# A change to a kernel

A Trainium2 kernel in raw Bass. Each change is traced through the code before it is run; then its result is given, and at the end why.

## The inputs

From the reference program:

~~~python
D_MODEL = 1024
BATCH = 1
SEQ = 1024
DEPTH = 1
N_META = 16
SSD_HEAD_DIM = 64
SSD_INNER = D_MODEL
SSD_HEADS = SSD_INNER // SSD_HEAD_DIM
SSD_GROUPS = 2
SSD_STATE = 128
SSD_CONV = 4
CHUNK = 128
SB_HEAD_DIM = 64
SB_WIDTH = D_MODEL
SB_HEADS = SB_WIDTH // SB_HEAD_DIM
Q_BLOCK = 128
MIX_WIDTH = SSD_INNER + SB_WIDTH
D_FF = 256 * ((8 * D_MODEL // 3 + 255) // 256)
FFN_CONV = 3
EPS = 1e-6
XBC_WIDTH = SSD_INNER + 2 * SSD_GROUPS * SSD_STATE
OFF_Z = 0
OFF_XBC = OFF_Z + SSD_INNER
OFF_DT = OFF_XBC + XBC_WIDTH
OFF_Q = OFF_DT + SSD_HEADS
OFF_K = OFF_Q + SB_WIDTH
OFF_V = OFF_K + SB_WIDTH
IN_COLS = OFF_V + SB_WIDTH
D_MIX = D_MODEL
NORM_EPS = 1e-6
GLA_HEADS = 4
GLA_DK = 64
GLA_DV = 128
GLA_KW = GLA_HEADS * GLA_DK
GLA_VW = GLA_HEADS * GLA_DV
GLA_GATE_RANK = 16
GLA_TAU = 16.0
GLA_CHUNK = 64
RWKV_HEAD = 64
RWKV_W = D_MIX - GLA_VW
RWKV_HEADS = RWKV_W // RWKV_HEAD
RWKV_DECAY_RANK = 64
RWKV_A_RANK = 64
RWKV_GN_EPS = 64e-5
GLA_IN = sum(GLA_SPLITS)
def setup_inputs(seed=0):
    out = dict(first_inputs(seed))
    for name, value in second_inputs(seed + 1).items():
        if name != "x":
            out[name + "_2"] = value
    return out
def setup_inputs(seed=0):
    import zlib
    import numpy as np
    out = dict(_drawn_inputs(seed))
    spreads = {}
    factors = {'ssd_conv_b': 5.757,
     'ffn_conv_b': 8.0,
     'gla_gate_bias_2': 5.15,
     'gla_norm_w_2': 4.399,
     'rwkv_w_up_2': 5.16,
     'rwkv_a0_2': 6.796,
     'rwkv_k_k_2': 15.944,
     'rwkv_k_a_2': 3.761,
     'rwkv_ln_w_2': 4.801,
     'rwkv_ln_b_2': 22.3}
    for name, (base, spread) in spreads.items():
        noise = np.random.default_rng([zlib.crc32(name.encode()), seed]).standard_normal(out[name].shape)
        drawn = base * np.exp(spread * noise) if base else spread * noise
        out[name] = __import__('jax').numpy.asarray(drawn.astype(out[name].dtype))
    for name, factor in factors.items():
        out[name] = (out[name] * factor).astype(out[name].dtype)
    return out
~~~

## The kernel

This version passes the check below. Parts that the changes do not touch are left out, as marked.

~~~python
from contextlib import ExitStack
import math
import concourse.bass as bass
# ... lines 4 to 9 stand in the diff
P = 128
D = 1024
DB = D // P
SEQ, META = 1024, 16
T = META + SEQ
BANK = 512
NT = 3
# ... lines 17 to 19 left out
TP = NCH * P
HD = 64
HEADS = 16
PAIRS = HEADS // 2
XBC_B = 12
CONV = 4
FFB = 22
# ... lines 27 to 32 stand in the diff
    _COLS[name] = (sum(v[1] for v in _COLS.values()), n)
for _name, _n in (("mix_pre_g", 8), ("ssd_norm_g", 8), ("sb_norm_g", 8), ("mix_post_g", 8), ("ffn_pre_g", 8),
                  ("ffn_post_g", 8), ("norm_w_2", 8), ("final_norm_w_2", 8), ("ssd_conv_w", XBC_B * CONV),
                  ("ssd_conv_b", XBC_B), ("ssd_d", PAIRS), ("ssd_dt_bias", 1), ("ssd_a_log", 1),
                  ("ffn_conv_w", FFB * 3), ("ffn_conv_b", FFB), ("gla_gate_bias_2", 2), ("gla_norm_w_2", 1),
                  ("rwkv_mu_2", 13), ("rwkv_w0_2", 4), ("rwkv_a0_2", 4), ("rwkv_k_k_2", 4), ("rwkv_k_a_2", 4),
                  ("rwkv_r_k_2", 4), ("rwkv_ln_w_2", 4), ("rwkv_ln_b_2", 4)):
# ... lines 40 to 43 left out
class Phase(ExitStack):
# ... lines 45 to 49 left out
    def semaphore(self, name):
        self.used.append(self.nc.alloc_semaphore(name=name))
        return self.used[-1]
    def clear(self):
        for sem in Phase.cleared:
            self.nc.release_semaphore(sem)
        for sem in self.used:
            self.nc.gpsimd.sem_clear(sem)
        Phase.cleared[:] = self.used
class Chain:
    def __init__(self, eng, sem, base=0, alone=None):
        self.eng, self.sem, self.base, self.n, self.alone = eng, sem, base, 0, alone
    def __call__(self, ins):
        self.n += 1
        ins.then_inc(self.sem, 1)
        if self.alone:
            lone_wait(self.alone, self.eng, self.sem, self.base + self.n)
        else:
            self.eng.wait_ge(self.sem, self.base + self.n)
# ... lines 69 to 71 left out
def col(S, name, i=0, n=1):
    at, _ = _COLS[name]
    return S.cols[:, at + i:at + i + n]
def dcol(S, name, b, per=1, j=0):
# ... lines 76 to 79 left out
def linear_buffers(nc, ctx, w, first, kb, tag, side="left", parts=1):
# ... lines 81 to 87 left out
    L.cut = ctx.semaphore(f"w_cut_{tag}")
    L.step = ctx.semaphore(f"w_cut_step_{tag}")
    L.products = ctx.semaphore(f"products_{tag}")
    L.emptied = ctx.semaphore(f"psum_emptied_{tag}")
# ... lines 92 to 96 left out
def stream_weights(sp, L, nb):
    if not L.fetched:
        fetch_first(sp, L)
    with sp.Fori(0, nb // SLOTS - 1) as i:
        for s in range(SLOTS):
            sp.wait_ge(L.cut, i * SLOTS + (s + 1))
            sp.dma_start(L.raw[:, s, :], L.w[bass.ds(i * SLOTS + (L.first + SLOTS + s), 1)]
                         .rearrange("a p n -> p (a n)")).then_inc(L.landed[s], 16)
    if nb % SLOTS:
        sp.wait_ge(L.cut, nb - SLOTS)
        sp.dma_start(L.raw[:, 0, :], L.w[L.first + nb - 1]).then_inc(L.landed[0], 16)
def cut_first(nc, S, pool, L, slots=SLOTS):
    for s in range(L.slots_cut, slots):
# ... lines 110 to 113 left out
        nc.gpsimd.tensor_tensor(L.lo[:, s, :], L.raw[:, s, :], L.hi[:, s, :], ALU.subtract).then_inc(L.cut, 1)
    L.slots_cut = slots
def cut_weights(nc, S, pool, L, nb):
    cut_first(nc, S, pool, L)
    def one(i, s):
# ... lines 119 to 123 left out
        nc.gpsimd.tensor_tensor(L.lo[:, s, :], L.raw[:, s, :], L.hi[:, s, :], ALU.subtract).then_inc(L.cut, 1)
# ... lines 125 to 129 left out
def products(nc, pe, L, xs, banks, first, nb, nt=NT, tb=TB, t0=0, after=None, ready=None):
    if first == 0:
        nc.tensor.sem_inc(L.products, SLOTS)
    def one(i, s, await_input=False):
        pe.wait_ge(L.emptied, i * SLOTS + (s + 1))
        for part in range(L.parts):
            w = s if L.parts == 1 else part
            pe.wait_ge(L.cut, (i * SLOTS + s) * L.parts + (part + 1))
# ... lines 138 to 175 left out
def norm_cut(nc, ctx, tag, src, g, kb, width, hi, lo, side="right"):
# ... lines 177 to 179 left out
    N.ysd, N.used, N.cut, N.cut_v = (ctx.semaphore(f"{n}_{tag}") for n in ("ys", "y_high", "y_cut", "y_cut_v"))
# ... lines 181 to 183 left out
def cut_by_scalar(nc, act, N):
    for k in range(N.kb):
        act.wait_ge(N.ysd, k + 1)
        nc.scalar.activation(N.hi[:, k, 0:N.width], N.y[k % len(N.y)], ACT.Copy).then_inc(N.used, 1)
def slot_used(dve, N, k):
# ... lines 189 to 191 left out
    elif b >= 0:
        dve.wait_ge(N.cut, sum(not by_vector(a) for a in range(b + 1)))
# ... lines 194 to 204 left out
def cut_by_pool(nc, pool, N):
    for k in range(N.kb):
        if not by_vector(k):
            pool.wait_ge(N.used, k + 1)
            nc.gpsimd.tensor_tensor(N.lo[:, k, 0:N.width], N.y[k % len(N.y)], N.hi[:, k, 0:N.width], ALU.subtract).then_inc(N.cut, 1)
def cut_ready(N, first=0):
    def ready(pe, k):
        if k >= first and by_vector(k - first):
            pe.wait_ge(N.cut_v, sum(by_vector(a) for a in range(k - first + 1)))
        elif k >= first:
            pe.wait_ge(N.cut, sum(not by_vector(a) for a in range(k - first + 1)))
    return ready
def norm_phase(nc, S, tag, src, g, kb, width, out, nt=NT, tb=TB, ahead=None, sync=None, extra=None, load=None, then=None):
    kind = out[0]
    with Phase(nc) as ctx:
# ... lines 220 to 223 left out
        sem = lambda n: ctx.semaphore(f"{n}_{tag}")
# ... lines 225 to 236 left out
        with nc.Block() as block:
            @block.scalar
            def _(act):
# ... lines 240 to 246 left out
                nc.scalar.activation(fm(rs[:, :], nt), ps, ACT.Ln, scale=1.0 / (kb * P), bias=S.eps[:, 0:1]).then_inc(log, 1)
                act.wait_ge(log, 1)
                nc.scalar.activation(rs[:, :], rs[:, :], ACT.Exp, scale=-0.5).then_inc(root, 1)
                if then:
# ... lines 251 to 259 left out
                    nc.scalar.activation(fm(then.rs[:, :], nt), S.ps[:, nt:2 * nt, 0:tb], ACT.Ln, scale=1.0 / (kb * P), bias=S.eps[:, 0:1]).then_inc(then_log, 1)
# ... lines 261 to 278 left out
            def _(dve):
                if load:
                    nc.vector.memset(load[0][:, :, T:TW], 0.0).then_inc(padded, 1)
# ... lines 282 to 287 left out
                if kind == "rs":
# ... lines 289 to 295 left out
                for k in range(kb):
                    if kind == "to":
# ... lines 298 to 306 left out
                    if kind == "add" and k >= 1 and by_vector(k - 1):
                        add(k - 1)
                if kind == "add":
                    add(kb - 1)
            if ahead or sync or load or kind == "to":
                @block.sync
                def _(sp):
                    if load:
                        for k in range(kb):
                            sp.dma_start(load[0][:, k, 0:T], load[1][:, k, :]).then_inc(landed[k], 16)
                    if ahead:
                        fetch_first(sp, ahead)
                    if kind == "to":
# ... lines 320 to 326 left out
            def _(pool):
# ... lines 328 to 331 left out
                if kind == "add":
# ... lines 333 to 337 left out
def constants_phase(nc, S, A):
    with Phase(nc) as ctx:
        sem = lambda n: ctx.semaphore(n)
        loaded, filled = sem("params_loaded"), sem("masks_filled")
        with nc.Block() as block:
            @block.sync
            def _(sp):
                sp.dma_start(S.cols[:, :], A["cols"]).then_inc(loaded, 16)
                sp.wait_ge(loaded, 16)
            @block.vector
            def _(dve):
                nc.vector.memset(S.ones[:, :], 1.0)
                nc.vector.memset(S.eps[:, :], EPS)
                nc.vector.memset(S.gn_eps[:, :], RWKV_GN_EPS)
            @block.gpsimd
            def _(pool):
                nc.gpsimd.memset(S.ident[:, :], 0.0).then_inc(filled, 1)
# ... lines 355 to 363 stand in the diff
                                        base=0, pattern=[[1, P]], channel_multiplier=-1)
def xbc_phase(nc, S, L, N, ahead):
    with Phase(nc) as ctx:
        raw = ctx.enter_context(nc.sbuf_tensor("xbc_raw", [P, SLOTS, CONV - 1 + TW], F32))
        acc = ctx.enter_context(nc.sbuf_tensor("xbc_acc", [P, SLOTS, TW], F32))
        sem = lambda n: ctx.semaphore(n)
        N.y = [raw[:, s, CONV - 1:] for s in range(SLOTS)] + [acc[:, s, :] for s in range(SLOTS)]
        zeroed, copied, conv, conv_step, silu = (sem(n) for n in ("conv_zeroed", "raw_copied", "conv_done", "conv_step", "silu_done"))
        with nc.Block() as block:
# ... lines 373 to 386 left out
            def _(act):
# ... lines 388 to 391 left out
                with act.Fori(0, XBC_B // SLOTS) as i:
                    for s in range(SLOTS):
                        act.wait_ge(L.products, done(L, i * SLOTS + s))
                        act.wait_ge(conv, i * SLOTS + (s + 1))
                        nc.scalar.activation(fm(raw[:, s, CONV - 1:]), psum_tn(S, s)[:, :, 0:TB], ACT.Copy,
                                             scale=1.0 / WSCALE).then_inc(copied, 1)
                        act.wait_ge(copied, i * SLOTS + (s + 1))
# ... lines 399 to 403 left out
            def _(dve):
# ... lines 405 to 408 left out
                with dve.Fori(0, XBC_B // SLOTS) as i:
                    for s in range(SLOTS):
                        b = i * SLOTS + s
                        step = Chain(dve, conv_step, b * (CONV - 1))
                        dve.wait_ge(copied, i * SLOTS + (s + 1))
# ... lines 414 to 423 left out
def z_dt_phase(nc, S, L):
    with Phase(nc) as ctx:
        NB = 9
        sem = lambda n: ctx.semaphore(n)
# ... lines 428 to 431 left out
        with nc.Block() as block:
# ... lines 433 to 443 left out
            def _(act):
                nc.scalar.sem_inc(L.emptied, SLOTS)
                nc.scalar.preload_act_table(ACT.Silu)
                with act.Fori(0, 4) as i:
                    for s in range(SLOTS):
                        act.wait_ge(L.products, done(L, i * SLOTS + s))
                        nc.scalar.activation(fm(blk(S.z[:, :, 0:TW], i * SLOTS + s)), psum_tn(S, s)[:, :, 0:TB], ACT.Silu,
                                             scale=1.0 / WSCALE).then_inc(L.emptied, 1)
# ... lines 452 to 457 left out
            def _(dve):
                step = Chain(dve, dts)
                nc.vector.memset(S.dt[:, :, T:TP], 0.0).then_inc(padded, 1)
# ... lines 461 to 467 left out
def ssd_phase(nc, S):
    QUADS, QH = 4, 4
    with Phase(nc) as ctx:
        sb = lambda n, shape: ctx.enter_context(nc.sbuf_tensor(n, shape, F32))
        sem = lambda n: ctx.semaphore(n)
# ... lines 473 to 504 left out
        with nc.Block() as block:
            @block.gpsimd
            def _(pool):
                nc.gpsimd.memset(state[:, :, :], 0.0).then_inc(s_state, 2)
                def fixed(c, s):
                    lone_wait(S, pool, s_diag, c * 2)
                    nc.gpsimd.tensor_copy(ch[:, s, :, :], S.xbc[:, :, bass.ds(c * P, P)]).then_inc(s_copied, 1)
# ... lines 512 to 514 left out
                def step(c, s, last_chunk):
                    if not last_chunk:
                        fixed_dt(c + 1, 1 - s)
                    lone_wait(S, pool, s_copied, c + 1)
# ... lines 519 to 532 left out
            def _(pe):
# ... lines 534 to 545 left out
                def rows(c, s, q):
# ... lines 547 to 556 left out
                def step(c, s, last_chunk):
                    seg = seg2[:, s, :, :]
                    pe.wait_ge(s_copied, c + 1)
# ... lines 560 to 600 left out
            def _(act):
                nc.scalar.sem_inc(s_seg, 2)
                nc.scalar.preload_act_table(ACT.Exp)
                def decays(c, s):
                    seg, ea = seg2[:, s, :, :], ea2[:, s, :, :]
                    for q in range(QUADS):
                        act.wait_ge(s_row, c * 4 + (q + 1))
                        rows = row_ps[q % 2].rearrange("p (a b n) -> p a b n", a=2, b=2)
# ... lines 609 to 620 left out
                        nc.scalar.activation(four, four, ACT.Exp, scale=-1.0).then_inc(s_exp, 1)
# ... lines 622 to 696 left out
QKV_B = 3 * PAIRS
NSTEP = 9
STEPS = PAIRS * NSTEP
LAG = 2
GROUPS = 3 * NT
class Step:
    def __init__(self, n):
        self.n, self.p, self.j = n, n // NSTEP, n % NSTEP
        self.rows = P if self.j else META
        self.keys = META + P * self.j
        self.wide = min(self.keys, SEQ)
        self.q0 = META + P * (self.j - 1) if self.j else 0
        self.k0 = SEQ - P * self.j
        self.slot = self.j % 3
    def cuts(self):
        return [(at, min(at + BANK, self.wide)) for at in range(0, self.wide, BANK)]
# ... lines 713 to 715 left out
ATT = [Step(n) for n in range(STEPS)]
def turns():
    out, count = {}, {"all": 0, "full": 0, "meta": 0, "pv": 0}
    for s in range(STEPS + LAG):
        mine = []
        if s < STEPS and ATT[s].j == 1:
            mine += [("v", ATT[s].p, i) for i in range(3)]
        if s >= LAG:
            mine += [("w", s - LAG, i) for i in range(1 + len(ATT[s - LAG].full()))]
        out[s] = []
        for kind, of, i in mine:
            r = Names()
            r.kind, r.of, r.i, r.at = kind, of, i, count["all"]
            count["all"] += 1
            if kind == "w":
                form = "full" if i else "meta"
                r.slot, r.form = count[form], form
                count[form] += 1
                r.pv = count["pv"]
                count["pv"] += 1
            out[s].append(r)
    return out
TURNS = turns()
LAST_TURN = {n: TURNS[n + LAG][-1].at for n in range(STEPS)}
PV_OF = {(r.form, r.slot): r.pv for s in TURNS for r in TURNS[s] if r.kind == "w"}
LAST_PV = {n: TURNS[n + LAG][-1].pv for n in range(STEPS)}
V_TURN = {p: max(r.at for r in TURNS[p * NSTEP + 1] if r.kind == "v") for p in range(PAIRS)}
def attention_phase(nc, S, L, N):
    WT = 3
# ... lines 745 to 760 stand in the diff
        z_more = flat[:, 2 * BANK:6 * BANK].rearrange("p (a n) -> p a n", a=2)[:, :, BANK:BANK + META]
        turn_ps = S.ps[:, 6, :]
        half = lambda a: slice(a * HD, (a + 1) * HD)
        o_ps = lambda n: S.ps[:, 7, 0:ATT[n].rows]
        with nc.Block() as block:
            @block.sync
            def _(sp):
                for b in range(SLOTS, QKV_B):
                    sp.wait_ge(L.cut, b - SLOTS + 1)
                    sp.dma_start(L.raw[:, b % SLOTS, :], L.w[L.first + b]).then_inc(L.landed[b % SLOTS], 16)
            @block.gpsimd
            def _(pool):
                def cut(b, part):
                    w = b % SLOTS
                    raw, hi, lo = L.raw[:, w, :], L.hi[:, w, :], L.lo[:, w, :]
                    if part == 0:
                        pool.wait_ge(L.landed[w], 16 * (b // SLOTS + 1))
                        nc.gpsimd.tensor_scalar(raw, raw, WSCALE, 1.0, ALU.mult, ALU.mult).then_inc(L.step, 1)
                    elif part == 1:
                        pool.wait_ge(L.step, 2 * b + 1)
                        pool.wait_ge(s_lin, NT * (b - SLOTS + 1))
                        nc.gpsimd.tensor_scalar(hi, raw, 1.0, 1.0, ALU.mult, ALU.mult).then_inc(L.step, 1)
# ... lines 783 to 819 stand in the diff
                    b, n = g // NT, g % NT
                    if k0 == 0:
                        pe.wait_ge(L.cut, b + 1)
                        if g >= 2:
                            pe.wait_ge(s_out, g - 1)
                    for kb in range(k0, k1):
                        hi, lo = (x[:, b % SLOTS, kb * P:(kb + 1) * P] for x in (L.hi, L.lo))
                        xhi, xlo = (x[:, kb, n * TB:(n + 1) * TB] for x in (S.xhi, S.xlo))
                        nc.tensor.matmul(lin_ps(g), hi, xhi, start=(kb == 0), stop=False)
                        nc.tensor.matmul(lin_ps(g), hi, xlo, start=False, stop=False)
                        last = nc.tensor.matmul(lin_ps(g), lo, xhi, start=False, stop=(kb == DB - 1))
                    if k0 < k1 == DB:
                        last.then_inc(s_lin, 1)
                def scores(n):
                    t = ATT[n]
                    if t.j == 0:
                        pe.wait_ge(s_out, GROUPS * t.p + 2 * NT)
                    pe.wait_ge(s_keep, 2 * n)
                    qs = [q[half(a), t.p % 2, t.q0:t.q0 + t.rows] for a in range(2)]
# ... lines 839 to 845 stand in the diff
                    last.then_inc(s_z, 1)
                def turn(r):
                    if r.at:
                        pe.wait_ge(s_copied, r.at)
                    if r.kind == "v":
# ... lines 851 to 866 stand in the diff
                    last.then_inc(s_turn, 1)
                def values(r):
                    t = ATT[r.of]
                    pe.wait_ge(s_copied, r.at + 1)
# ... lines 871 to 879 stand in the diff
                                                    start=False, stop=(m == t.j - 1), skip_group_check=True)
                    last.then_inc(s_pv, 1)
                for g in range(GROUPS):
                    linear(g, 0, DB)
                for s in range(STEPS + LAG):
                    if s < STEPS:
                        scores(s)
                    rounds, g = TURNS[s], s + GROUPS
                    for i, r in enumerate(rounds):
                        turn(r)
                        if g < QKV_B * NT:
                            linear(g, DB * i // len(rounds), DB * (i + 1) // len(rounds))
                        if i and rounds[i - 1].kind == "w":
                            values(rounds[i - 1])
                    if rounds and rounds[-1].kind == "w":
                        values(rounds[-1])
                    if not rounds and g < QKV_B * NT:
                        linear(g, 0, DB)
            @block.scalar
            def _(act):
                def place(g):
                    b, n = g // NT, g % NT
                    p, kind = b // 3, b % 3
                    w = min(TB, T - n * TB)
                    act.wait_ge(s_lin, g + 1)
                    if kind == 0:
                        if p >= 2:
                            act.wait_ge(s_z, NSTEP * (p - 1))
                        out = q[:, p % 2, n * TB:n * TB + w]
                    else:
                        if kind == 2 and p >= 1:
                            act.wait_ge(s_turn, V_TURN[p - 1] + 1)
# ... lines 912 to 917 stand in the diff
                    u = 2 * n + a
                    if i == 0:
                        act.wait_ge(s_z, n + 1)
                        if n >= 3:
                            act.wait_ge(s_turn, LAST_TURN[n - 3] + 1)
                    out, scale, done_ = ((beta[t.slot], 0.125, s_beta), (keep, -0.125, s_keep))[i % 2]
                    if i % 2 and u >= 2:
                        act.wait_ge(s_scan, u - 1)
                    if i == 3 and t.j == 3:
                        if t.p:
                            act.wait_ge(s_w, 2 * (n - 3))
                            act.wait_ge(s_turn, LAST_TURN[n - 4] + 1)
                        nc.scalar.activation(beta_more[:, :, :], z_more, ACT.Sigmoid, scale=0.125)
                        nc.scalar.activation(keep_more[:, :, :], z_more, ACT.Sigmoid, scale=-0.125).then_inc(s_more, 1)
                    nc.scalar.activation(out[0:t.rows, a, 0:t.wide], z_ps(a)[0:t.rows, 0:t.wide], ACT.Sigmoid, scale=scale).then_inc(done_, 1)
                def copy(r):
                    act.wait_ge(s_turn, r.at + 1)
# ... lines 935 to 948 stand in the diff
                        n = len(ATT[r.of].full()[r.i - 1])
                        out, of = wt[:, r.slot % WT, 0:n, :], turn_ps[:, 0:n * P].rearrange("p (a n) -> p a n", n=P)
                    nc.scalar.activation(out, of, ACT.Copy).then_inc(s_copied, 1)
                def store(n):
                    t = ATT[n]
                    act.wait_ge(s_pv, LAST_PV[n] + 1)
                    nc.scalar.activation(S.z[:, t.p, t.q0:t.q0 + t.rows], o_ps(n), ACT.Copy).then_inc(s_o, 1)
                nc.scalar.preload_act_table(ACT.Sigmoid)
                for j in range(DB):
                    act.wait_ge(N.ysd, j + 1)
                    nc.scalar.activation(N.hi[:, j, 0:N.width], N.y[j % len(N.y)], ACT.Copy).then_inc(N.used, 1)
                    place(j)
                place(DB)
                for s in range(STEPS + LAG):
                    rounds = TURNS[s]
                    for i in range(max(4, len(rounds))):
                        if s < STEPS and i < 4:
# ... lines 966 to 968 left out
                    if s + GROUPS < QKV_B * NT:
# ... lines 970 to 973 left out
            def _(dve):
                cut_by_vector(nc, S, dve, N)
                dve.wait_ge(N.used, N.kb)
                dve.wait_ge(N.cut_v, N.kb // 4)
                dve.wait_ge(N.cut, N.kb - N.kb // 4)
                nc.vector.memset(prod[:, :, 0:1], 1.0).then_inc(s_one, 1)
# ... lines 980 to 986 stand in the diff
                    if t.keys == t.wide:
                        x = keep[0:t.rows, a, 0:t.keys - 1]
                        nc.vector.tensor_tensor_scan(out[:, 1:t.keys], x, x, 1.0, ALU.mult, ALU.min).then_inc(s_scan, 1)
                        return
                    x, more = keep[:, a, 0:t.wide], keep_more[:, a, 0:META - 1]
                    nc.vector.tensor_tensor_scan(out[:, 1:t.wide + 1], x, x, 1.0, ALU.mult, ALU.min).then_inc(s_part, 1)
                    dve.wait_ge(s_more, t.p + 1)
                    dve.wait_ge(s_part, 2 * t.p + a + 1)
                    nc.vector.tensor_tensor_scan(out[:, t.wide + 1:t.keys], more, more, out[:, t.wide:t.wide + 1], ALU.mult, ALU.min).then_inc(s_scan, 1)
                for s in range(STEPS):
                    for a in range(2):
                        scan(s, a)
def linear_phase(nc, S, L, xs, nb, out, nt=NT, tb=TB, t0=0, plus=None, after=None, silu=None, norm=None, norm_from=0):
    banks = lambda s: S.ps[:, nt * s:nt * s + nt, :]
    with nc.Block() as block:
# ... lines 1002 to 1012 left out
        if plus is None:
            @block.scalar
            def _(act):
# ... lines 1016 to 1018 left out
                for first, end, func in ((0, nb if silu is None else silu, ACT.Copy), (silu, nb, ACT.Silu)):
# ... lines 1020 to 1022 left out
                    with act.Fori(first // SLOTS, end // SLOTS) as i:
                        for s in range(SLOTS):
                            act.wait_ge(L.products, done(L, i * SLOTS + s))
                            nc.scalar.activation(fm(blk(out, i * SLOTS + s), nt), banks(s)[:, :, 0:tb], func,
                                                 scale=1.0 / WSCALE).then_inc(L.emptied, 1)
# ... lines 1028 to 1034 left out
        else:
            @block.vector
            def _(dve):
                nc.vector.sem_inc(L.emptied, SLOTS)
                with dve.Fori(0, nb // SLOTS) as i:
                    for s in range(SLOTS):
                        dve.wait_ge(L.products, done(L, i * SLOTS + s))
                        nc.vector.scalar_tensor_tensor(fm(blk(out, i * SLOTS + s), nt), banks(s)[:, :, 0:tb], 1.0 / WSCALE,
                                                       fm(blk(plus, i * SLOTS + s), nt), ALU.mult, ALU.add).then_inc(L.emptied, 1)
FTAPS = 3
def ffn_up_phase(nc, S, L, N):
    with Phase(nc) as ctx:
        sb = lambda n: ctx.enter_context(nc.sbuf_tensor(n, [P, TW], F32))
        sem = lambda n: ctx.semaphore("ffn_" + n)
# ... lines 1049 to 1052 left out
        with nc.Block() as block:
# ... lines 1054 to 1064 left out
            def _(act):
# ... lines 1066 to 1069 left out
                with act.Fori(0, FFB) as i:
                    act.wait_ge(L.products, done(L, i * 2))
                    act.wait_ge(s_conv, i)
                    nc.scalar.activation(fm(raw[:, FTAPS - 1:]), psum_tn(S, 0)[:, :, 0:TB], ACT.Copy, scale=1.0 / WSCALE).then_inc(s_raw, 1)
# ... lines 1074 to 1078 left out
                    nc.scalar.activation(blk(S.fhi, i), f[:, :], ACT.Copy).then_inc(s_hi, 1)
# ... lines 1080 to 1101 left out
        sb = lambda n, shape, dt: ctx.enter_context(nc.sbuf_tensor(n, shape, dt))
        S.fhi, S.flo = sb("f_hi", [P, FFB, TW], F16), sb("f_lo", [P, FFB, TW], F16)
# ... lines 1104 to 1112 left out
SUB = 64
# ... lines 1114 to 1119 left out
RWKV_P = 4
# ... lines 1121 to 1128 left out
def second_masks(nc, S, pool, s_set):
    step = Chain(pool, s_set)
    step(nc.gpsimd.memset(S.same[:, :], 0.0))
    for a in range(2):
        half = slice(a * SUB, (a + 1) * SUB)
        nc.gpsimd.tensor_copy(S.incl[half, :], S.upper[half, half])
        nc.gpsimd.tensor_copy(S.excl[half, :], S.strict[half, half])
        last = nc.gpsimd.memset(S.same[half, half], 1.0)
# ... lines 1137 to 1141 left out
def second_in_phase(nc, S, A, L, N, W, D, plast, dec):
    with Phase(nc) as ctx:
        sem = lambda n: ctx.semaphore("si_" + n)
# ... lines 1145 to 1185 left out
        with nc.Block() as block:
            @block.sync
            def _(sp):
                sp.dma_start(up[:, :], A["decay_a_up"]).then_inc(s_up, 16)
                sp.dma_start(gate_up[:, :], A["gate_up"]).then_inc(s_up, 16)
                def park(b):
                    for kind, src, ready in ((KAP_KIND, kap, None), (BT_KIND, bt, (s_fin, b + 1)), (RT_KIND, ub(b, R_), (s_rv, 2 * b + 2)),
# ... lines 1193 to 1197 left out
                        sp.dma_start(D.units[:, :, kind, b, :].rearrange("c p t -> p c t"), src.rearrange("p (c t) -> p c t", t=P)).then_inc(s_parked[b], 16)
# ... lines 1199 to 1229 left out
            def _(pool):
# ... lines 1231 to 1240 left out
                def keys(b):
# ... lines 1242 to 1260 left out
            def _(pe):
# ... lines 1262 to 1299 left out
                def removal(b):
# ... lines 1301 to 1306 left out
                    for c in range(NUNIT):
                        for par in range(2):
                            for hh in range(2):
                                rows, cols = slice(hh * HD, (hh + 1) * HD), slice((2 * c + par) * SUB, (2 * c + par + 1) * SUB)
# ... lines 1311 to 1313 left out
                for i in range(SECOND_B):
                    linear(i)
                    b, kind = divmod(i - R0, 3)
# ... lines 1317 to 1432 left out
            def _(dve):
# ... lines 1434 to 1503 left out
                for n in range(1, HALF - 1):
                    w = HALF - 1 - n
                    part = tmp[:, 0:2 * n * w].rearrange("p (s j i) -> p s j i", s=2, j=n)
# ... lines 1507 to 1540 left out
def gla_units_phase(nc, S, u, qi, ki, kst, dec):
    H = GLA_HEADS
    with Phase(nc) as ctx:
        sb = lambda n, shape: ctx.enter_context(nc.sbuf_tensor("gu_" + n, shape, F32))
        sem = lambda n: ctx.semaphore("gu_" + n)
# ... lines 1546 to 1549 left out
        s_zero, s_in, s_tp, s_tok, s_a, s_am, s_ds, s_used, s_st, s_out = (sem(n) for n in (
# ... lines 1551 to 1553 left out
        half = lambda h: slice((h % 2) * HD, (h % 2 + 1) * HD)
# ... lines 1555 to 1652 left out
def gla_finish_phase(nc, S, u, mhi, mlo):
    H = GLA_HEADS
    with Phase(nc) as ctx:
        sb = lambda n: ctx.enter_context(nc.sbuf_tensor("gf_" + n, [P, 2, SEQ], F32))
        sem = lambda n: ctx.semaphore("gf_" + n)
# ... lines 1658 to 1701 left out
def rwkv_units_phase(nc, S, D, plast, yb):
    H = RWKV_H
    with Phase(nc) as ctx:
        sb = lambda n, shape: ctx.enter_context(nc.sbuf_tensor("ru_" + n, shape, F32))
        sem = lambda n: ctx.semaphore("ru_" + n)
# ... lines 1707 to 1728 left out
        half = lambda h: slice((h // RWKV_P) * HD, (h // RWKV_P + 1) * HD)
# ... lines 1730 to 1737 left out
        with nc.Block() as block:
# ... lines 1739 to 1892 left out
            def _(dve):
# ... lines 1894 to 1913 left out
                def keys(c):
                    dve.wait_ge(s_zt, c + 1)
                    dve.wait_ge(s_w, c)
# ... lines 1917 to 1947 left out
            def _(act):
                for c in range(-1, NUNIT):
                    now, ahead = c >= 0, c + 1 < NUNIT
                    n, s = c + 1, (c + 1) % 2
                    if ahead:
                        act.wait_ge(s_akm, n + 1)
                        nc.scalar.activation(aa[:, :, :].rearrange("p (a q) n -> p a q n", a=2), aa_ps, ACT.Copy).then_inc(s_aam, 1)
# ... lines 1955 to 1957 left out
                        nc.scalar.activation(tok[:, s, 1:3, :, :, :].rearrange("p j q a n -> p (j q a n)"), high_ps, ACT.Copy).then_inc(s_tokv, 1)
                        act.wait_ge(s_q, n + 1)
                        act.wait_ge(s_dx, n)
                        nc.scalar.activation(ay[:, :, :], bank(3)[:, 0:BANK // 2].rearrange("p (h n) -> p h n", h=H), ACT.Copy).then_inc(s_qm, 1)
                    if ahead:
                        act.wait_ge(s_w, n + 1)
                        nc.scalar.activation(nw[:, s, :, :, :].rearrange("p h a n -> p (h a n)"), low_ps, ACT.Copy, scale=-1.0).then_inc(s_nw, 1)
                    if now:
                        act.wait_ge(s_yd, c + 1)
                        nc.scalar.activation(yb[:, :, c * P:(c + 1) * P], y_ps.rearrange("p (q n) -> p q n", q=RWKV_P), ACT.Copy).then_inc(s_y, 1)
def rwkv_finish_phase(nc, S, dev, bonus, gate, mhi, mlo, ahead, fetched):
    with Phase(nc) as ctx:
        sb = lambda n, slots: ctx.enter_context(nc.sbuf_tensor("rf_" + n, [P, slots, SEQ], F32))
        sem = lambda n: ctx.semaphore("rf_" + n)
# ... lines 1972 to 1981 left out
        with nc.Block() as block:
            @block.scalar
            def _(act):
# ... lines 1985 to 1990 left out
                def high(b):
                    act.wait_ge(s_v, b * V + 3)
                    nc.scalar.activation(mhi[:, b + RWKV_P, :], dev[:, b, :], ACT.Copy).then_inc(s_hi, 1)
                def root(b):
# ... lines 1995 to 1997 left out
                    nc.scalar.activation(fm(rs[:, b % 2, :], 2), var[b % 2], ACT.Ln, scale=1.0 / HD, bias=S.gn_eps[:, 0:1]).then_inc(s_ln, 1)
                    act.wait_ge(s_ln, b + 1)
                    nc.scalar.activation(rs[:, b % 2, :], rs[:, b % 2, :], ACT.Exp, scale=-0.5).then_inc(s_rt, 1)
# ... lines 2001 to 2044 left out
def scratch(nc, name, shape, dt=F32):
    return nc.dram_tensor(name, shape, dt, kind="Internal").ap()
def second_layer(nc, S, A, out):
    h = S.h[:, :, META:T]
# ... lines 2049 to 2054 left out
    with Phase(nc) as ctx:
        sb = lambda e, n, shape, dt=F32, **kw: e.enter_context(nc.sbuf_tensor(n, shape, dt, **kw))
        S.same, S.incl2 = (sb(ctx, n, [P, P]) for n in ("same_chunk", "incl2"))
        S.incl, S.excl, S.eye2 = (sb(ctx, n, [P, SUB]) for n in ("incl", "excl", "eye2"))
        S.scan = sb(ctx, "scan_starts", [P, SEQ])
        plast, dec = sb(ctx, "rwkv_last", [P, RWKV_P, NSUB]), sb(ctx, "gla_dec", [P, 2, NSUB])
        s_set, s_parked, s_back, s_result = (ctx.semaphore(n) for n in ("masks_set", "h_parked", "parked_back", "result_out"))
        S.xhi, S.xlo = (sb(ctx, n, [P, DB, SEQ], F16, side="right") for n in ("second_x_hi", "second_x_lo"))
# ... lines 2063 to 2090 left out
        res = sb(ctx, "result_fm", [P, DB, SEQ])
        norm_phase(nc, S, "final", back, "final_norm_w_2", DB, SEQ, ("to", res, out, s_result), 2, BANK)
    S.free_h()
def persistent(nc, ctx, S):
    sb = lambda n, shape, dt=F32: ctx.enter_context(nc.sbuf_tensor(n, shape, dt))
    S.cols = sb("params", [P, NCOL])
    S.ones = sb("ones", [P, P])
# ... lines 2098 to 2105 stand in the diff
    with ExitStack() as ctx:
        S = Names()
        Phase.cleared.clear()
        persistent(nc, ctx, S)
        constants_phase(nc, S, A)
        with ExitStack() as mix:
            sb = lambda n, shape, dt=F32: mix.enter_context(nc.sbuf_tensor(n, shape, dt))
# ... lines 2113 to 2157 left out
def lay_out(inputs):
# ... lines 2159 to 2164 left out
    feature = lambda a: np.ascontiguousarray(a.reshape(-1, P).T)
# ... lines 2166 to 2217 left out
~~~

## The check

Each version is built for the chip and then run in the instruction-level simulator with its race detector on. The run must end, and the outputs must be finite and agree with the reference within bounds. A version can fail by a data race, a semaphore race, a deadlock, NaN or inf, wrong values, a read of memory that it has not written, or a refusal by the build. The simulator fills memory that was never written with NaN and refuses most reads of bytes that still belong to an earlier tile.

## Change 1, to the kernel above

~~~diff
--- before.py
+++ after.py
@@ -4,6 +4,7 @@
 from concourse import mybir
 F32 = mybir.dt.float32
 F16 = mybir.dt.float16
+BF16 = mybir.dt.bfloat16
 U32 = mybir.dt.uint32
 ALU = mybir.AluOpType
 ACT = mybir.ActivationFunctionType
@@ -27,6 +28,7 @@
 EPS = 1e-6
 RWKV_GN_EPS = 64e-5
 WSCALE = 64.0
+NEVER = -1e9
 SLOTS = 2
 _COLS = {}
 def _col(name, n):
@@ -355,9 +357,20 @@
                 nc.gpsimd.memset(S.upper[:, :], 1.0).then_inc(filled, 1)
                 pool.wait_ge(filled, 2)
                 nc.gpsimd.memset(S.strict[:, :], 1.0).then_inc(filled, 1)
-                pool.wait_ge(filled, 3)
+                nc.gpsimd.memset(S.one16[:, :], 0.0).then_inc(filled, 1)
+                nc.gpsimd.memset(S.never16[:, :], 0.0).then_inc(filled, 1)
+                nc.gpsimd.memset(S.of_head[:, :], 1.0).then_inc(filled, 1)
+                pool.wait_ge(filled, 6)
+                nc.gpsimd.affine_select(out=S.of_head[:, 0:1], in_=S.of_head[:, 0:1], compare_op=ALU.is_ge, fill=0.0,
+                                        base=META - 1, pattern=[[0, 1]], channel_multiplier=-1)
+                nc.gpsimd.affine_select(out=S.of_head[:, 1:2], in_=S.of_head[:, 1:2], compare_op=ALU.is_ge, fill=0.0,
+                                        base=-META, pattern=[[0, 1]], channel_multiplier=1)
                 nc.gpsimd.affine_select(out=S.ident[:, :], in_=S.ident[:, :], compare_op=ALU.not_equal, fill=1.0,
                                         base=0, pattern=[[-1, P]], channel_multiplier=1)
+                nc.gpsimd.affine_select(out=S.one16[:, :], in_=S.one16[:, :], compare_op=ALU.not_equal, fill=1.0,
+                                        base=0, pattern=[[-1, P]], channel_multiplier=1)
+                nc.gpsimd.affine_select(out=S.never16[:, :], in_=S.never16[:, :], compare_op=ALU.is_gt, fill=NEVER,
+                                        base=1 - P, pattern=[[1, P]], channel_multiplier=1)
                 nc.gpsimd.affine_select(out=S.upper[:, :], in_=S.upper[:, :], compare_op=ALU.is_ge, fill=0.0,
                                         base=0, pattern=[[1, P]], channel_multiplier=-1)
                 nc.gpsimd.affine_select(out=S.strict[:, :], in_=S.strict[:, :], compare_op=ALU.is_gt, fill=0.0,
@@ -745,16 +758,17 @@
     with Phase(nc) as ctx:
         sem = lambda n: ctx.semaphore(f"att_{n}")
         sb = lambda n, shape, dt=F32: ctx.enter_context(nc.sbuf_tensor(f"att_{n}", shape, dt))
-        q, k, v = sb("q", [P, 2, T]), sb("k", [P, 2, T]), sb("v", [P, T])
-        vt = sb("v_tokens", [P, 2, NSTEP, P])
+        q, k, v = sb("q", [P, 2, T]), sb("k", [P, 2, T]), sb("v", [P, T + META])
+        vt, vm = sb("v_tokens", [P, 2, NSTEP - 1, P]), sb("v_meta", [2 * META, 2, P])
         beta = [sb(f"beta{i}", [P, 2, min(META + P * (6 + i), SEQ)]) for i in range(3)]
         keep = sb("keep", [P, 2, SEQ])
+        mq = sb("meta_weights", [P, 3, 2, META])
         beta_more, keep_more = sb("beta_more", [P, 2, META]), sb("keep_more", [P, 2, META])
         prod = sb("kept", [P, 3, TW])
-        wt, wm = sb("w_turned", [P, WT, 4, P]), sb("w_meta", [META, 2, 2, P])
+        wt, wm = sb("w_turned", [P, WT, 4, P]), sb("w_meta", [2 * META, 2, P])
         N.y = [prod[:, j, :] for j in range(2)]
-        (s_lin, s_out, s_z, s_beta, s_keep, s_mask, s_one, s_scan, s_w, s_turn, s_copied, s_pv, s_o, s_more, s_part) = (sem(n) for n in (
-            "lin", "out", "z", "beta", "keep", "mask", "one", "scan", "w", "turn", "copied", "pv", "o", "more", "part"))
+        (s_lin, s_out, s_z, s_beta, s_keep, s_one, s_scan, s_w, s_turn, s_copied, s_pv, s_o, s_more, s_part) = (sem(n) for n in (
+            "lin", "out", "z", "beta", "keep", "one", "scan", "w", "turn", "copied", "pv", "o", "more", "part"))
         flat = S.ps[:, :, :].rearrange("p a n -> p (a n)")
         lin_ps = lambda g: S.ps[:, g % 2, 0:TB]
         z_ps = lambda a: flat[:, (2 + 2 * a) * BANK:(4 + 2 * a) * BANK]
@@ -783,37 +797,30 @@
                     else:
                         pool.wait_ge(L.step, 2 * b + 2)
                         nc.gpsimd.tensor_tensor(lo, raw, hi, ALU.subtract).then_inc(L.cut, 1)
-                def masks(n, a):
-                    t, u = ATT[n], 2 * n + a
-                    w = t.rows
-                    pool.wait_ge(s_keep, u + 1)
-                    for x, fill in ((beta[t.slot], 0.0), (keep, 1.0)):
-                        x = x[0:w, a, 0:w]
-                        last = nc.gpsimd.affine_select(out=x, in_=x, compare_op=ALU.is_gt, fill=fill, base=1 - w,
-                                                       pattern=[[1, w]], channel_multiplier=1)
-                    last.then_inc(s_mask, 1)
                 def weights(n, a):
                     t, u = ATT[n], 2 * n + a
                     x = beta[t.slot][0:t.rows, a, 0:t.wide]
                     pool.wait_ge(s_scan, u + 1)
-                    last = nc.gpsimd.tensor_tensor(x, x, prod[0:t.rows, u % 3, 0:t.wide], ALU.mult)
-                    if t.keys > t.wide:
-                        x = beta_more[:, a, :]
-                        last = nc.gpsimd.tensor_tensor(x, x, prod[:, u % 3, t.wide:t.keys], ALU.mult)
-                    last.then_inc(s_w, 1)
+                    pool.wait_ge(s_beta, u + 1)
+                    main = t.keys - META
+                    m = x[:, main:t.keys] if t.keys == t.wide else beta_more[:, a, :]
+                    if main:
+                        nc.gpsimd.tensor_tensor(x[:, 0:main], x[:, 0:main], prod[0:t.rows, u % 3, 0:main], ALU.mult)
+                    nc.gpsimd.tensor_tensor(mq[0:t.rows, t.slot, a, :], m, prod[0:t.rows, u % 3, main:t.keys], ALU.mult).then_inc(s_w, 1)
                 cut_first(nc, S, pool, L)
                 cut_by_pool(nc, pool, N)
                 for b in range(SLOTS, 4):
                     for part in range(3):
                         cut(b, part)
+                cut(4, 0)
                 for n in range(STEPS + 1):
-                    for a in range(2):
-                        if n < STEPS:
-                            masks(n, a)
-                        if n >= 1:
+                    if n >= 1:
+                        for a in range(2):
                             weights(n - 1, a)
-                    if n < STEPS and (b := 3 * ATT[n].p + 4 + ATT[n].j // 3) < QKV_B:
-                        cut(b, ATT[n].j % 3)
+                    if n < STEPS:
+                        b, part = 3 * ATT[n].p + 4 + (ATT[n].j + 1) // 3, (ATT[n].j + 1) % 3
+                        if b < QKV_B:
+                            cut(b, part)
             @block.tensor
             def _(pe):
                 def linear(g, k0, k1):
@@ -839,7 +846,10 @@
                     ks = [k[half(a), t.p % 2, t.k0:T] for a in range(2)]
                     for lo_, hi_ in t.cuts():
                         for a in range(2):
-                            last = nc.tensor.matmul(z_ps(a)[0:t.rows, lo_:hi_], qs[a], ks[a][:, lo_:hi_], start=True, stop=True)
+                            last = nc.tensor.matmul(z_ps(a)[0:t.rows, lo_:hi_], qs[a], ks[a][:, lo_:hi_], start=True, stop=(lo_ > 0))
+                    for a in range(2):
+                        last = nc.tensor.matmul(z_ps(a)[0:t.rows, 0:t.rows], S.one16[0:t.rows, 0:t.rows], S.never16[0:t.rows, P - t.rows:P],
+                                                start=False, stop=True)
                     if t.j == 3:
                         for a in range(2):
                             last = nc.tensor.matmul(z_more[:, a, :], q[half(a), t.p % 2, T - P:T], k[half(a), t.p % 2, SEQ:T], start=True, stop=True)
@@ -851,16 +861,17 @@
                         if r.i == 0:
                             pe.wait_ge(s_out, GROUPS * (r.of + 1))
                         for m in range(4 * r.i, min(4 * r.i + 4, NSTEP)):
-                            w = min(P, T - m * P)
-                            last = nc.tensor.transpose(turn_ps[0:w, (m % 4) * P:(m % 4 + 1) * P], v[:, m * P:m * P + w], S.ident[:, :])
+                            if m == NSTEP - 1:
+                                last = nc.tensor.transpose(turn_ps[0:2 * META, 0:P], v[:, m * P:T + META], S.ident[:, :])
+                            else:
+                                last = nc.tensor.transpose(turn_ps[:, (m % 4) * P:(m % 4 + 1) * P], v[:, m * P:(m + 1) * P], S.ident[:, :])
                     else:
                         t = ATT[r.of]
                         w = beta[t.slot]
                         if r.i == 0:
                             pe.wait_ge(s_w, 2 * r.of + 2)
-                            for a in range(2):
-                                x = w[0:t.rows, a, t.keys - META:t.keys] if t.keys == t.wide else beta_more[:, a, :]
-                                last = nc.tensor.transpose(turn_ps[0:META, a * P:a * P + t.rows], x, S.ident[0:t.rows, 0:t.rows])
+                            last = nc.tensor.transpose(turn_ps[0:2 * META, 0:t.rows], mq[0:t.rows, t.slot, :, :].rearrange("p a n -> p (a n)"),
+                                                       S.ident[0:t.rows, 0:t.rows])
                         else:
                             for i, (a, m) in enumerate(t.full()[r.i - 1]):
                                 last = nc.tensor.transpose(turn_ps[:, i * P:(i + 1) * P], w[:, a, m * P:(m + 1) * P], S.ident[:, :])
@@ -871,9 +882,8 @@
                     if r.i == 0:
                         if r.of:
                             pe.wait_ge(s_o, r.of)
-                        for a in range(2):
-                            last = nc.tensor.matmul(o_ps(r.of)[half(a)], vt[0:META, t.p % 2, NSTEP - 1, half(a)], wm[:, r.slot % 2, a, 0:t.rows],
-                                                    start=True, stop=(t.j == 0), skip_group_check=True)
+                        last = nc.tensor.matmul(o_ps(r.of), vm[:, t.p % 2, :], wm[:, r.slot % 2, 0:t.rows],
+                                                start=True, stop=(t.j == 0), skip_group_check=True)
                     else:
                         for i, (a, m) in enumerate(t.full()[r.i - 1]):
                             last = nc.tensor.matmul(o_ps(r.of)[half(a)], vt[:, t.p % 2, NSTEP - 1 - t.j + m, half(a)], wt[:, r.slot % WT, i, :],
@@ -912,6 +922,8 @@
                         x = k[:, p % 2, :] if kind == 1 else v[:, :]
                         first, end = T - 1 - n * TB, T - 1 - n * TB - w
                         out = x[:, first:end:-1] if end >= 0 else x[:, first::-1]
+                        if kind == 2 and n == 0:
+                            nc.scalar.activation(v[:, T + META - 1:T - 1:-1], lin_ps(g)[:, 0:META], ACT.Copy, scale=1.0 / WSCALE)
                     nc.scalar.activation(out, lin_ps(g)[:, 0:w], ACT.Copy, scale=1.0 / WSCALE).then_inc(s_out, 1)
                 def odds(n, i):
                     t, a = ATT[n], i // 2
@@ -935,14 +947,17 @@
                     if r.kind == "v":
                         if r.of >= 2:
                             act.wait_ge(s_pv, LAST_PV[NSTEP * (r.of - 1) - 1] + 1)
-                        n = min(4, NSTEP - 4 * r.i)
-                        w = P if r.i < 2 else META
-                        out, of = vt[0:w, r.of % 2, 4 * r.i:4 * r.i + n, :], turn_ps[0:w, 0:n * P].rearrange("p (a n) -> p a n", n=P)
+                        if r.i == 2:
+                            nc.scalar.activation(vm[:, r.of % 2, half(0)], turn_ps[0:2 * META, half(0)], ACT.Copy, scale=S.of_head[0:2 * META, 0:1])
+                            nc.scalar.activation(vm[:, r.of % 2, half(1)], turn_ps[0:2 * META, half(1)], ACT.Copy,
+                                                 scale=S.of_head[0:2 * META, 1:2]).then_inc(s_copied, 1)
+                            return
+                        out, of = vt[:, r.of % 2, 4 * r.i:4 * r.i + 4, :], turn_ps.rearrange("p (a n) -> p a n", n=P)
                     elif r.form == "meta":
                         if r.slot >= 2:
                             act.wait_ge(s_pv, PV_OF["meta", r.slot - 2] + 1)
                         rows = ATT[r.of].rows
-                        out, of = wm[:, r.slot % 2, :, 0:rows], turn_ps[0:META, 0:2 * P].rearrange("p (a n) -> p a n", a=2)[:, :, 0:rows]
+                        out, of = wm[:, r.slot % 2, 0:rows], turn_ps[0:2 * META, 0:rows]
                     else:
                         if r.slot >= WT:
                             act.wait_ge(s_pv, PV_OF["full", r.slot - WT] + 1)
@@ -980,7 +995,7 @@
                 dve.wait_ge(s_one, 1)
                 def scan(n, a):
                     t, u = ATT[n], 2 * n + a
-                    dve.wait_ge(s_mask, u + 1)
+                    dve.wait_ge(s_keep, u + 1)
                     if u >= 3:
                         dve.wait_ge(s_w, u - 2)
                     out = prod[0:t.rows, u % 3, :]
@@ -2098,8 +2113,10 @@
     S.ident = sb("ident", [P, P])
     S.upper = sb("upper", [P, P])
     S.strict = sb("strict", [P, P])
+    S.one16, S.never16 = sb("one16", [P, P], BF16), sb("never16", [P, P], BF16)
     S.eps = sb("eps", [P, 1])
     S.gn_eps = sb("gn_eps", [P, 1])
+    S.of_head = sb("of_head", [P, 2])
     S.waited = ctx.enter_context(nc.semaphore("waited"))
     S.ps = ctx.enter_context(nc.psum_tensor("ps", [P, 8, BANK], F32))
 def program(nc, A, out):
~~~

### Trace

1. Hunks in order.
 - `BF16` and `NEVER = -1e9` are new names.
 - `constants_phase`: `one16`, `never16`, `of_head` are filled on Pool; the wait on `filled` goes from 3 to 6.
 - Attention buffers: `v` is T+META wide, `vt` has 8 slots, `vm` and `mq` are new, `wm` is [32, 2, P]; `s_mask` goes.
 - Pool: `masks` goes; `weights` waits on `s_beta` and writes `mq`; the cuts move one part earlier.
 - PE scores: a bf16 mask matmul is added in banks 2 and 4.
 - PE turns: the v tail and the meta weights become 32-row transposes in bank 6; one meta values matmul writes bank 7.
 - ACT: a second copy of 16 v columns; `vm` is filled with per-partition scales.
 - DVE: `scan` waits `s_keep`.
 - Persistent allocations follow.

2. Constants: are the values and counts right? The increments are ident 1, upper 2, strict 3, one16 4, never16 5, of_head 6, so `pool.wait_ge(filled, 6)` meets exactly the full total and precedes every select. `of_head[:, 0:1]` keeps 1 where 15-p >= 0, so p = 0..15; column 1 keeps p >= 16. `one16` is the identity. `never16` keeps 0 where 1-128+i+p > 0, else -1e9. The slice `[0:w, 128-w:128]` turns that into 1-w+i+p > 0, the removed mask's predicate. For w = 16 the columns are 112..127, so both row counts agree.

3. Does the mask matmul give beta 0 and keep 1? It adds I.T @ never16 onto columns 0:rows. At -1e9, scale 0.125 gives sigmoid near -1.25e8, which is 0; scale -0.125 gives 1. These are the old fills. The rest adds zero. bf16 operands are legal and the output is fp32 PSUM.

4. Accumulation bits in that matmul. For j = 8, cut 0:512 writes bank 2 (a=0) and bank 4 (a=1) with `start=True`, and 512:1024 writes banks 3 and 5. Each start clears only its own bank, by the Trainium skill's PSUM page, so columns 0:128 in banks 2 and 4 still have their bits set and the mask adds. For j = 3, `z_more` starts in banks 3 and 5, while width 400 uses only 2 and 4. The mask's output is on the same partitions 0:rows as the group it closes. Increment `s_z` sits on the last matmul, and the skill says matmuls complete in program order.

5. Can a mask matmul overlap a score matmul from another row tile in one bank? With rows = 128 the mask uses all array rows. With j = 0 it has K = 16 at partition 0, while the a=1 score has its operands at partition 64 and also writes bank 4. The PSUM page warns that different row tiles must not access one bank at once. The mask for a=0 stands between them, and the TensorE page describes MATMULs as strict FIFO in start and end, but with overlap. This stays a small open risk on the chip; the check is a simulator run, and nothing printed shows that it reports this pair within one queue.

6. Removal of `masks`: who orders keep and beta? ACT emits beta a0, keep a0, beta a1, keep a1. `dve.wait_ge(s_keep, u + 1)` covers the scan's read of keep. `pool.wait_ge(s_beta, u + 1)` covers the beta read. The next keep write of the same a waits `s_scan >= u - 1`, which is the scan of u-2. Every dropped edge has a direct replacement.

7. `weights` slices. j=0: keys 16, main 0, the first multiply is skipped and mq takes x[:, 0:16] on 16 rows. j=1: main 128, mq takes 128:144. j=8: keys 1040, wide 1024, main 1024, mq takes `beta_more` and prod 1024:1040. Blocks in `full()` need only 0:main. The main multiply has no increment; each GpSimd core takes the next instruction after its own share, so the second's completion over all eight cores covers the first.

8. Can mq be overwritten while PE still transposes it? Slot j%3 is reused by step n from n-3. Pool does not wait on `s_turn` itself. But beta for n is written after ACT waits `LAST_TURN[n - 3] + 1`, and Pool waits that beta's `s_beta`. The chain closes the suspicion. For n = 3 it waits LAST_TURN[0]+1; across pairs, 9 is a multiple of 3, so n = 9 reuses n = 6's slot.

9. `beta_more` is now read only. ACT rewrites it at j=3 after `s_w >= 2*(n-3)`, which counts both halves of the previous j=8 step. Its data reaches Pool through `s_more`, the scan, then `s_scan`.

10. Cut order. Upfront: b=2, 3 whole, then (4,0). n=0 gives (4,1), n=1 (4,2), n=2 (5,0), n=8 (7,0), n=9 (7,1): no gap or repeat. The last is b=23, at p=6, j=2..4. (4,0) needs the DMA released by `L.cut >= 3`, given by b=2.

11. Deadlock through the earlier part 1? (4,1) at n=0 waits `s_lin` 9, all from the nine initial groups, which need only cuts 0..2. (5,1) at n=3 waits 12: group 11 is done at PE step 2, which needs `turn` of step 0, hence weights(0), issued at n=1. Generally part 1 at n needs PE step n-1, whose turn needs weights(n-3); Pool has already issued weights(n-1). Linear group 12 at step 3 needs (4,2), at n=1. No cycle appears.

12. The v tail. Token t lies at column 1039-t. The new copy writes 1055..1040 from tokens 0..15, so columns 1040+i repeat 1024+i. It follows the `V_TURN` wait, and the ordinary copy after it in ACT's strict FIFO carries `s_out`, so both source reads precede lin_ps reuse. The transpose reads 1024:1056, exactly 32 written columns, after `s_out >= 9*(p+1)`.

13. `vm` and `wm`. Scaled copies leave head 0 on rows 0..15 and head 1 on rows 16..31, filling all 32x128 entries. The scale is a [32, 1] pointer, a form that the ScalarE page gives. Transposed mq puts a*16+n on partitions. The 32-row product therefore selects each head's 16 keys. Key 128j+n corresponds to column 1024+n in every step. Slot reuse is held by the `LAST_PV` wait before the `return` and by `PV_OF["meta", slot-2]`. `vt` indices 8-j+m reach at most 7, within 8 slots.

14. Bank 7: one start over 128 partitions clears all quadrants before either half adds. The half-wise matmuls then accumulate, and the next start waits `s_o`.

15. Space: `vt`+`vm` balance, `wm` loses 1024 bytes, `mq` adds 384, `v` 64, the constants 520. Attention shrinks slightly; other phases grow about half a KiB, and their totals cannot be formed from printed lines.

16. The riskiest new access is the Pool write of mq without its own turn wait; `act.wait_ge(s_turn, LAST_TURN[n - 3] + 1)` followed by `pool.wait_ge(s_beta, u + 1)` closes it. The row-tile overlap at j=0 and the partial-width stop remain as residual doubts. The forecast is a pass.

Verdict before the run: it passes the check (chance of passing: 82 in 100).

### Result

The version passed the check. It also gave the right result on a Trainium2 chip.

## Why change 1 passed

A near version failed with a semaphore race:

~~~text
SemaphoreRace: Pool (I-65) waits for semaphore $102 masks_filled >= 2, which can be met by Pool (I-62) (incremented it to 1), Pool (I-63) (incremented it to 2) and also by Pool (I-62) (incremented it to 1), DVE (I-59) (incremented it to 3): on hardware the wait may pass after either.
~~~

From that version to this one:

~~~diff
--- before.py
+++ after.py
@@ -352,5 +352,4 @@
                 nc.vector.memset(S.eps[:, :], EPS)
                 nc.vector.memset(S.gn_eps[:, :], RWKV_GN_EPS)
-                nc.vector.memset(S.of_head[:, :], 1.0).then_inc(filled, 1)
             @block.gpsimd
             def _(pool):
@@ -361,4 +360,5 @@
                 nc.gpsimd.memset(S.one16[:, :], 0.0).then_inc(filled, 1)
                 nc.gpsimd.memset(S.never16[:, :], 0.0).then_inc(filled, 1)
+                nc.gpsimd.memset(S.of_head[:, :], 1.0).then_inc(filled, 1)
                 pool.wait_ge(filled, 6)
                 nc.gpsimd.affine_select(out=S.of_head[:, 0:1], in_=S.of_head[:, 0:1], compare_op=ALU.is_ge, fill=0.0,
~~~

The easiest place to break was the semaphore `filled` in `constants_phase`. `pool.wait_ge(filled, 2)` stands after the memsets of `S.ident` and `S.upper`, and is meant to be met by those two increments alone.

In the near version, `nc.vector.memset(S.of_head[:, :], 1.0).then_inc(filled, 1)` stood in the vector block. Nothing orders that engine with Pool there, so a count of 2 could be ident plus upper, or ident plus `of_head`. The message says this: Pool I-62 and I-63 can meet the wait, and so can I-62 and DVE I-59. Reading I-62 as the `S.ident` memset, I-63 as the `S.upper` one and I-59 as the `S.of_head` one is likely; the message prints no buffer names.

The passing version puts `nc.gpsimd.memset(S.of_head[:, :], 1.0).then_inc(filled, 1)` on Pool, after the wait for 2. All six printed increments then come from Pool, and only two stand before that wait. `pool.wait_ge(filled, 6)` needs all six, so both selects on `S.of_head` follow its memset.

The rule, from the message: a wait must not be met by different sets of increments. Even in the near version the full-total wait guarded the selects; no chip run of the near version is shown, so whether it would go wrong on the chip is not known.

The trace in hindsight. Step 2 came closest to deciding it: it counted "ident 1, upper 2, strict 3, one16 4, never16 5, of_head 6" and found the wait for 6 equal to the full total. That recounts correctly. It did not ask which engines could meet the middle `pool.wait_ge(filled, 2)`, the very wait named in the near message, and step 16 named another access as riskiest.

The simulator pass and the right chip result leave no failure seen from the open doubts of steps 5 and 15. One right chip run does not prove that the overlap in step 5 is safe on every run.

To carry over. When a change adds an increment to a semaphore that already has a wait for a partial count, check which engine issues it and whether it is ordered after that wait or after the increments that the wait counts; matching the final total is not enough.
